# A change to a kernel

A Trainium2 kernel in raw Bass. Each change is traced through the code before it is run; then its result is given, and at the end why.

## The inputs

From the reference program:

~~~python
D_MODEL = 1024
BATCH = 1
SEQ = 512
DEPTH = 2
HEAD_DIM = 64
N_HEADS = D_MODEL // HEAD_DIM
N_MIXERS = 4
GROUP_HEADS = N_HEADS // N_MIXERS
GROUP_WIDTH = GROUP_HEADS * HEAD_DIM
D_FF = 4 * D_MODEL
NORM_EPS = 1e-6
Q_BLOCK = 128
NEG_INF = -1e30
FORCE = 1e30
TINY = 1e-30
N_BUCKETS = 32
MAX_DISTANCE = 128
N_BIAS_HEADS = 3 * GROUP_HEADS
MOBA_BLOCK = 256
MOBA_TOPK = 3
MOBA_Q_CHUNK = 64
NSA_KV_DIM = HEAD_DIM
CMP_LEN = 32
CMP_STRIDE = 16
CMP_HIDDEN = 256
SLC_LEN = 64
SLC_TOPN = 4
WINDOW = 512
DIFF_HALF = HEAD_DIM // 2
SPLIT_SIZES = ((GROUP_WIDTH,) * 3
               + (GROUP_WIDTH,) * 3
               + (GROUP_WIDTH,)
               + (NSA_KV_DIM,) * 6
               + (3 * GROUP_HEADS,)
               + (GROUP_WIDTH,) * 3)
D_IN = sum(SPLIT_SIZES)
D_FF_2 = 2816
D_POOL = 256
POOL_WINDOWS = (2, 4, 8, 16)
POOL_GROUP = D_POOL // len(POOL_WINDOWS)
D_CONV = 256
CONV_WIDTH = 3
NA_HEADS = 8
NA_HEAD_DIM = 64
D_NA = NA_HEADS * NA_HEAD_DIM
def setup_inputs(seed=0):
    out = dict(first_inputs(seed))
    for name, value in second_inputs(seed + 1).items():
        if name != "x":
            out[name + "_2"] = value
    return out
def setup_inputs(seed=0):
    import zlib
    import numpy as np
    out = dict(_drawn_inputs(seed))
    spreads = {}
    factors = {'cmp_pos_k': 23.094,
     'cmp_pos_v': 3.044,
     'diff_lambda': 15.2,
     'pool_scale_2': 3.249,
     'rpb_2': 64.0}
    for name, (base, spread) in spreads.items():
        noise = np.random.default_rng([zlib.crc32(name.encode()), seed]).standard_normal(out[name].shape)
        drawn = base * np.exp(spread * noise) if base else spread * noise
        out[name] = jnp.asarray(drawn.astype(out[name].dtype))
    for name, factor in factors.items():
        out[name] = (out[name] * factor).astype(out[name].dtype)
    return out
~~~

## The kernel

This version passes the check below. Parts that the changes do not touch are left out, as marked.

~~~python
import math
from collections import namedtuple
from contextlib import ExitStack
import numpy as np
import concourse.bass as bass
from concourse import mybir
ALU = mybir.AluOpType
ACT = mybir.ActivationFunctionType
AX = mybir.AxisListType
F32 = mybir.dt.float32
F32R = mybir.dt.float32r
P = 128
DEPTH = 2
SEQ = 512
D_MODEL = 1024
NT = SEQ // P
NC = D_MODEL // P
HEAD = 64
# ... lines 19 to 33 left out
DIFF_HALF = HEAD // 2
# ... lines 35 to 55 left out
SLOTS = 4
BLOCKS_AT = 12 * SEQ
PIECE = NC * P
# ... lines 59 to 72 left out
GP_SETUP = NC // 2
# ... lines 74 to 77 left out
GP_NA = GP_FFN
# ... lines 79 to 99 left out
STATS = 8
# ... lines 101 to 165 left out
def emit(nc, x_in, weights, const_in, bucket_in, par1_in, par2_in, table_in, rpb_in, out):
    with ExitStack() as ctx:
        def sb(name, shape, dtype=F32):
            return ctx.enter_context(nc.sbuf_tensor(name, shape, dtype))
        def sem(name):
            return ctx.enter_context(nc.semaphore(name))
        bias_rows = nc.dram_tensor("bias_rows", (12, SEQ + P), F32, kind="Internal").ap()
        bias_scratch = nc.dram_tensor("bias_scratch", (12, P, SEQ + P), F32, kind="Internal").ap()
        xT = sb("xT", [P, NC, SEQ])
# ... lines 175 to 177 left out
        opH = sb("opH", [P, NC, SEQ], F32R)
        opL = sb("opL", [P, NC, SEQ], F32R)
        wraw = sb("wraw", [P, SLOTS, PIECE])
        wH = sb("wH", [P, SLOTS, PIECE], F32R)
# ... lines 182 to 188 left out
        with ExitStack() as blocks_ctx:
            blocks_ctx.enter_context(nc.sbuf_tensor("below_blocks", [P, BLOCKS_AT], F32))
            blk = blocks_ctx.enter_context(nc.sbuf_tensor("blk", [P, CMP_LEN, 2 * HEAD], F32R))
            blkH, blkL = blk[:, :, 0:HEAD], blk[:, :, HEAD:2 * HEAD]
        with ExitStack() as scaled_ctx:
            scaled_ctx.enter_context(nc.sbuf_tensor("below_scaled", [P, 16 * SEQ], F32))
            scaledL = scaled_ctx.enter_context(nc.sbuf_tensor("scaledL", [P, NC, SEQ], F32R))
        big = sb("big", [P, 32 * SEQ])
        rows = sb("rows", [P, 2, SEQ])
# ... lines 198 to 202 left out
        with ExitStack() as centre_ctx:
            centre = centre_ctx.enter_context(nc.sbuf_tensor("centre", [P, SEQ], F32R))
# ... lines 205 to 211 left out
        ident, ones = c("ident"), c("ones")
# ... lines 213 to 275 left out
        chunk_squares = space[:, 28:30, :]
        stat = rows[:, 1, :]
        square_sum, variance = space[:, 30, :], space[:, 31, :]
# ... lines 279 to 293 left out
        eps_norm, eps_ln, one_col = bit(1), bit(1), bit(1)
# ... lines 295 to 302 left out
        def bank(name):
            return ctx.enter_context(nc.psum_tensor(name, [P, SEQ], F32))
        acc = [bank("acc0"), bank("acc1")]
        scp = [bank("score0"), bank("score1")]
        trp = [bank("trans0"), bank("trans1")]
        outp, spare = bank("outp"), bank("spare")
        w_loaded = [sem(f"w_loaded{s}") for s in range(SLOTS)]
        pieces_done, half_streamed = sem("pieces_done"), sem("half_streamed")
        evacuated = [sem("evacuated0"), sem("evacuated1")]
        const_rest = sem("const_rest")
        const_loaded, table_loaded = sem("const_loaded"), sem("table_loaded")
        x_loaded = [sem(f"x_loaded{t}") for t in range(NT)]
        par_loaded, rpb_loaded = sem("par_loaded"), sem("rpb_loaded")
        split_done, high_done = sem("split_done"), sem("high_done")
        op_raw, op_hi, op_lo = sem("op_raw"), sem("op_hi"), sem("op_lo")
# ... lines 318 to 325 stand in the diff
        pe_end, act_end, dve_end, pool_end = sem("pe_end"), sem("act_end"), sem("dve_end"), sem("pool_end")
        x_turned, vec_ready, vec_copied, tab_set = (sem("x_turned"), sem("vec_ready"), sem("vec_copied"),
                                                            sem("tab_set"))
        scaled_hi, scaled_lo, out_done = sem("scaled_hi"), sem("scaled_lo"), sem("out_done")
        squared, summed, rstd_ready = sem("squared"), sem("summed"), sem("rstd_ready")
        chunk_squared, square_added = sem("chunk_squared"), sem("square_added")
        stat_ready, ln_stat_ready = sem("stat_ready"), sem("ln_stat_ready")
        ln_summed, ln_squared, ln_var, ln_rstd, ln_scaled = (
            sem("ln_summed"), sem("ln_squared"), sem("ln_var"), sem("ln_rstd"), sem("ln_scaled"))
# ... lines 335 to 337 left out
        bias_loaded = [None if a is None else sem(f"bias_loaded{n}") for n, a in enumerate(stage_bias)]
# ... lines 339 to 361 left out
        def settle(eng, *waits):
            waits = [(s, eng.compute_val(value)) for s, value in waits]
            eng.wait_ge(const_loaded, 16)
            for s, value in waits:
                eng.wait_ge(s, value)
        def begin(eng, stage):
            settle(eng, *[(end, stage) for end in (pe_end, act_end, dve_end, pool_end)])
        def finish(eng, end):
            eng.drain().then_inc(end, 1)
        out_banks = [acc + trp, [spare, outp, scp[1], scp[0]]]
        def out_rows(half, t):
            return big[:, (2 * t + half) * SEQ:(2 * t + half + 1) * SEQ]
        def x_bank(t, half):
# ... lines 375 to 380 stand in the diff
            return bank[:, :].rearrange("p (k s) -> p k s", k=SLOTS)
        @block.sync
        def _(sp):
            first = CONST["neg_rows"][1]
            sp.dma_start(const[:, 0:first], const_in[:, 0:first]).then_inc(const_loaded, 16)
            def piece(offset, width, slot, split):
                if split is not None:
                    sp.wait_ge(split_done, split)
# ... lines 389 to 391 left out
            for t in range(NT):
                if t < SLOTS - 1:
                    piece(t * size, PIECE, t, None)
                sp.dma_start(big[:, t * D_MODEL:(t + 1) * D_MODEL], x_in[t * P:(t + 1) * P, :]).then_inc(x_loaded[t], 16)
# ... lines 396 to 402 left out
            for n in range(SLOTS, 6 * SLOTS):
# ... lines 404 to 407 left out
                elif n >= 2 * SLOTS and n % 2 == 0:
# ... lines 409 to 413 left out
            for n, r_gu in zip(PARTS2, R_GU):
# ... lines 415 to 429 left out
            for half, t, copied in [(0, t, (out_copied[0], t + 1)) for t in range(NT)] + [
# ... lines 431 to 433 left out
                cols = slice(half * SEQ, (half + 1) * SEQ)
                sp.dma_start(out[t * P:(t + 1) * P, cols], out_rows(half, t)).then_inc(stored, 16)
            sp.wait_ge(stored, 2 * NT * 16)
        @block.tensor
        def _(pe):
            def product(slot, rnd, accum, n=NC, hi=opH, lo=opL, ready=None):
                pe.wait_ge(split_done, rnd * SLOTS + slot + 1)
# ... lines 441 to 447 left out
                mm.then_inc(pieces_done, 1)
            def group(j, rnd, gp, n=NC, hi=opH, lo=opL, ready=None):
                pe.wait_ge(evacuated[j % 2], gp + j // 2)
                product(j, rnd, acc[j % 2], n, hi, lo, ready)
            def four(rnd, gp, n=NC, hi=opH, lo=opL, ready=None):
                for j in range(SLOTS):
                    group(j, rnd, gp, n, hi, lo, ready if j == 0 else None)
# ... lines 455 to 458 left out
            def first_groups(n, rnd, gp, banks, folded=None):
                for j in range(2):
                    pe.wait_ge(evacuated[j], gp)
                pe.wait_ge(split_done, rnd * SLOTS + len(banks))
                for k in range(NC):
                    pe.wait_ge(op_hi, n * NC + (k + 1))
                    w = slice(k * P, (k + 1) * P)
                    for j, bank in enumerate(banks):
                        pe.matmul(bank[:, :], wH[:, j, w], opH[:, k, :], start=k == 0, stop=False)
                        if j != folded:
                            pe.matmul(bank[:, :], wL[:, j, w], opH[:, k, :], start=False, stop=False)
                for j, bank in enumerate(banks):
                    for k in range(NC):
                        pe.wait_ge(op_lo, n * NC + (k + 1))
                        mm = pe.matmul(bank[:, :], wH[:, j, k * P:(k + 1) * P], opL[:, k, :],
                                       start=False, stop=k == NC - 1)
                    mm.then_inc(pieces_done, 1)
            def centred_group(d, rounds, gp, n, hi, lo, m):
                rnd, slot, accum = rounds + d // SLOTS, d % SLOTS, acc[d % 2][:, :]
                pe.wait_ge(evacuated[d % 2], gp + d // 2)
                pe.wait_ge(split_done, rnd * SLOTS + (slot + 1))
                for k in range(n):
                    w = slice(k * P, (k + 1) * P)
                    pe.matmul(accum, wH[:, slot, w], hi[:, k, :], start=k == 0, stop=False)
                    pe.matmul(accum, wH[:, slot, w], lo[:, k, :], start=False, stop=False)
                    pe.matmul(accum, wL[:, slot, w], hi[:, k, :], start=False, stop=False)
                    if d == 2 and k == n - 4:
                        pe.wait_ge(evacuated[0], gp + 1)
                        pe.matmul(scp[0][:, :], ones, xT[:, 0, :], start=True, stop=True).then_inc(centre_summed, 1)
                if d == 2:
                    pe.wait_ge(centre_ready, m + 1)
                    pe.matmul(scp[1][:, :], share[:, :], centre[:, :], start=True, stop=True
                              ).then_inc(centre_out, 1)
                pe.matmul(accum, share[:, :], centre[:, :], start=False, stop=True).then_inc(pieces_done, 1)
# ... lines 493 to 499 stand in the diff
                keep_warm(rnd, 3)
                pe.wait_ge(last_squared, last)
                pe.matmul(scp[0][:, :], ones, last_square, start=False, stop=True).then_inc(summed, 1)
                keep_warm(rnd, 13)
                finish(pe, pe_end)
# ... lines 505 to 515 stand in the diff
                    pass
            def half_of(a, hh):
                return a[HEAD * hh:HEAD * (hh + 1)]
            def q_tile(hh, t, q=qT):
                return half_of(q, hh)[:, t * P:(t + 1) * P]
            def v_head(hh, v=v_nat):
                return lambda j: v[:, j, HEAD * hh:HEAD * (hh + 1)]
            def three(accum, slot, w, k, first, last, hi=opH, lo=opL):
                pe.matmul(accum, wH[:, slot, w], hi[:, k, :], start=first, stop=False)
                pe.matmul(accum, wH[:, slot, w], lo[:, k, :], start=False, stop=False)
                return pe.matmul(accum, wL[:, slot, w], hi[:, k, :], start=False, stop=last)
            def attention(layer):
                at = layer * MAPS1
                done, gp = layer * (ROUNDS1 * SLOTS), layer * GPS1 + GP_SETUP
                def open_piece(name):
                    m = A_BANK[name]
                    pe.wait_ge(evacuated[m % 2], gp + m // 2)
                    pe.wait_ge(split_done, done + (A_AT[name] + 1))
                    return A_AT[name] % SLOTS, acc[m % 2][:, :]
                def piece(name, cuts=(2, 5, NC - 1)):
                    slot, to = open_piece(name)
                    order = MIX_ORDER if name == STREAM[-1] else range(NC)
                    for n, k in enumerate(order):
                        mm = three(to, slot, slice(k * P, (k + 1) * P), k, n == 0, n == NC - 1)
                        if n == NC - 1:
                            mm.then_inc(pieces_done, 1)
                        elif name == STREAM[-1] and n == OUT_A - 1:
# ... lines 543 to 548 left out
                def landed(name):
                    m = A_BANK[name]
                    pe.wait_ge(evacuated[m % 2], gp + (m // 2 + 1))
# ... lines 552 to 559 left out
                def compress(n):
                    slot = A_AT[f"C{n}"] % SLOTS
                    pe.wait_ge(split_done, done + (A_AT[f"C{n}"] + 1))
# ... lines 563 to 568 left out
                    mm.then_inc(pieces_done, 1)
# ... lines 570 to 695 left out
                def out_group(d, order, first_block, first_piece, m):
                    pe.wait_ge(evacuated[m % 2], gp + m // 2)
                    for n, k in enumerate(order):
                        block = first_block + n
                        index = R_ATT * SLOTS + first_piece + block // NC
                        if block % NC == 0 or n == 0:
                            pe.wait_ge(split_done, done + (index + 1))
# ... lines 703 to 706 left out
                        if block % NC == NC - 1:
                            mm.then_inc(pieces_done, 1)
# ... lines 709 to 743 left out
            def na_piece(layer, n):
                pe.wait_ge(evacuated[n % 2], layer * GPS2 + (GP_B2 + GP_NA + n // 2))
                pe.wait_ge(split_done, layer * (ROUNDS2 * SLOTS) + ((ROUND_B2 + ROUND_NA) * SLOTS + n + 1))
                slot, accum = n % SLOTS, acc[n % 2][:, :]
                for k in range(NC):
# ... lines 749 to 752 left out
                    if k == NC - 1:
                        mm.then_inc(pieces_done, 1)
# ... lines 755 to 761 left out
            def neighbourhood(layer):
# ... lines 763 to 765 left out
                gp = layer * GPS2 + (GP_B2 + GP_NA)
                def scores(u):
# ... lines 768 to 770 left out
                    if t == 0:
                        for name in (f"q{pair}", f"k{pair}"):
                            pe.wait_ge(evacuated[NA_AT[name] % 2], gp + (NA_AT[name] // 2 + 1))
# ... lines 774 to 842 left out
            def turn_x(t):
                pe.wait_ge(x_loaded[t], 16)
                for k in range(NC):
                    half = k // SLOTS
                    if t >= 2 and k % SLOTS == 0:
                        pe.wait_ge(evacuated[half], t - 1)
# ... lines 849 to 876 left out
            for layer in range(DEPTH):
# ... lines 878 to 882 left out
                pe.matmul(scp[0][:, :], ones, stat, start=True, stop=True).then_inc(summed, 1)
# ... lines 884 to 909 left out
            for k in range(NC):
                half = k // SLOTS
                pe.wait_ge(out_ready, max(k + 1, half * (SLOTS + 2)))
                for t in range(NT):
                    mm = pe.transpose(out_banks[half][t][:, k % SLOTS * P:(k % SLOTS + 1) * P],
                                      xT[:, k, t * P:(t + 1) * P], ident)
# ... lines 916 to 918 left out
        def _(act):
            def copy(to, src, scale=1.0):
                return act.activation(to, src, ACT.Copy, scale=scale)
            def power(rs, src, scale, eps, n_ready):
                act.activation(rs, src, ACT.Ln, scale=scale, bias=eps)
                act.drain()
                act.activation(rs, rs, ACT.Exp, scale=-0.5).then_inc(n_ready, 1)
            def op_high(src, k, n=None):
                if n is not None:
                    act.wait_ge(op_raw, n * NC + k + 1)
                copy(opH[:, k, :], src[:, k, :]).then_inc(op_hi, 1)
            def norm(n):
                act.wait_ge(summed, n + 1)
                power(rows[:, 0, :], scp[0][:, :], 1.0 / D_MODEL, eps_norm, rstd_ready)
# ... lines 933 to 935 left out
            def centred_squares(m, gp, rounds):
                def next_high(d):
                    rnd, slot = rounds + d // SLOTS, d % SLOTS
                    act.wait_ge(w_loaded[slot], rnd * 16 + 32)
                    act.wait_ge(pieces_done, rnd * SLOTS + (slot + 1))
                    copy(wH[:, slot, :], wraw[:, slot, :]).then_inc(next_rounded, 1)
                next_high(0)
                next_high(1)
                act.wait_ge(centre_summed, m + 1)
                copy(centre[:, :], scp[0][:, :], -1.0 / P).then_inc(centre_ready, 1)
                next_high(2)
                for k in range(NC):
                    if 3 <= k < NC - 1:
# ... lines 949 to 971 stand in the diff
                finish(act, act_end)
            def load_t5(to, head, heads, loaded):
                act.dma_start(to, bass.AP(bias_scratch.tensor, head * (P * (SEQ + P)) + (P - 1),
                                          [[SEQ + P - 1, P], [P * (SEQ + P), heads], [1, SEQ]])
                              ).then_inc(loaded, 16)
            def load_stage_bias(stage):
                first = {0: HEADS, 4: 2 * HEADS, 6: 0}[stage // 2 * 2]
                load_t5(stage_bias[stage], first + stage % 2 * 2, 2, bias_loaded[stage])
            def attention(layer):
                at = layer * MAPS1
                done = layer * (ROUNDS1 * SLOTS)
                def high_for(n):
                    slot = n % SLOTS
                    settle(act, (w_loaded[slot], layer * (ROUNDS1 * 16) + (n // SLOTS * 16 + 32)),
                           (pieces_done, done + (n + 1)))
                    copy(wH[:, slot, :], wraw[:, slot, :]).then_inc(high_done, 1)
                def out_of(name):
                    m = A_BANK[name]
                    act.wait_ge(pieces_done, done + (A_AT[name] + 1))
                    scale = 1.0
                    if name[0] == "v":
                        to = vT
                    elif name[0] in "qk":
                        core = int(name[1])
                        to = cores[core]["qk".index(name[0])]
                        if name[0] == "q":
                            scale = (DIFF_HALF if core in (2, 3) else HEAD) ** -0.5
                    elif name[0] == "p":
                        to, scale = side[:, 4 + int(name[1]), :], HEAD ** -0.5
                    else:
                        to = side[:, "cswg".index(name), :]
                    src = trp[m % 2] if name in "wg" else acc[m % 2]
                    copy(to, src[:, :], scale).then_inc(evacuated[m % 2], 1)
                    if name[0] == "v":
                        act.drain().then_inc(v_ready, 1)
                def values_by_key(core):
                    act.wait_ge(v_turned, layer * 6 + (core + 1))
                    copy(flat2(cores[core][2]), spare[:, :]).then_inc(v_copied, 1)
# ... lines 1010 to 1021 left out
                act.activation(gates, outp[:, :].rearrange("p (t g) -> p t g", t=NT)[:, :, 0:12], ACT.Exp,
                               scale=-1.0).then_inc(gate_exp, 1)
# ... lines 1024 to 1030 left out
                act.wait_ge(pieces_done, done + (A_AT["C7"] + 1))
                copy(rows[:, 1, 0:CMP_HIDDEN], scp[0][:, 0:CMP_HIDDEN]).then_inc(hid_out, 1)
# ... lines 1033 to 1040 left out
                act.activation(gt[:, :, 0:N_CMP], gx[:, :, 0:N_CMP], ACT.Square).then_inc(hid_sq, 1)
                act.wait_ge(hid_poly, layer + 1)
                act.activation(gt[:, :, 0:N_CMP], gt[:, :, 0:N_CMP], ACT.Exp,
                               scale=-2.0 * math.sqrt(2.0 / math.pi)).then_inc(hid_exp, 1)
# ... lines 1045 to 1071 left out
                def exponential(u):
                    x, pb = UNITS[u], 2 * SLOT_OF[u]
                    width = tiles_of(x)
                    if x.kind == "stick":
# ... lines 1076 to 1083 left out
                        act.activation(t, t, ACT.Ln, bias=one_col).then_inc(exped, 2)
# ... lines 1085 to 1104 left out
                def mix_high(n):
# ... lines 1106 to 1108 left out
                    elif n == OUT_A:
                        act.wait_ge(pieces_done, done + R_ATT * SLOTS)
# ... lines 1111 to 1114 left out
                    copy(opH[:, k, :], mixT[:, k, :]).then_inc(mix_hi, 1)
                for i in range(N_STEPS):
# ... lines 1117 to 1137 left out
                    for pair in range(PAIRS):
                        if i == LAST[4 + pair] + 4:
                            act.wait_ge(stage_read, layer * STAGES_A + (5 + pair))
                            act.activation(rows[:, 0, :], mixT[:, 6 + pair, :], ACT.Square).then_inc(df_sq, 1)
# ... lines 1142 to 1166 left out
            def neighbourhood(layer):
                mb = layer * (2 * NA_UNITS) + DEPTH * MAPS1
                tb = layer * (2 * NA_UNITS) + DEPTH * TRS1
                def out_of(n):
                    name = NA_ORDER[n]
                    act.wait_ge(pieces_done, layer * (ROUNDS2 * SLOTS) + ((ROUND_B2 + ROUND_NA) * SLOTS + n + 1))
                    q, kk, _ = na_qkv(int(name[1]))
                    src, done = (outp if n == 2 else acc[n % 2])[:, :], evacuated[n % 2]
                    by_row = src.rearrange("p (r c) -> p r c", r=GRID_H)
                    if name[0] == "q":
                        copy(q.rearrange("p (t r c) -> p r t c", r=GRID_H, t=NT),
                             src.rearrange("p (r t c) -> p r t c", r=GRID_H, t=NT), HEAD ** -0.5).then_inc(done, 1)
                    elif name[0] == "k":
                        copy(kk.rearrange("p (c r) -> p r c", r=GRID_H), by_row).then_inc(done, 1)
                    elif name[0] == "v":
                        copy(vT.rearrange("p (c r) -> p r c", r=GRID_H), by_row).then_inc(done, 1)
                        act.drain().then_inc(v_ready, 1)
                    else:
                        copy(side[:, int(name[1]), :], src).then_inc(done, 1)
                def values_by_key(pair):
                    act.wait_ge(v_turned, layer * NA_PAIRS + (DEPTH * 6 + pair + 1))
                    copy(flat2(na_qkv(pair)[2]), spare[:, :]).then_inc(v_copied, 1)
                def exponential(u):
                    width = NA_KEYS[u % NT]
                    for hh in range(2):
# ... lines 1192 to 1195 left out
                        act.activation(prob[:, m % 4, 0:width], score[:, hh, 0:width], ACT.Exp,
                                       bias=negmax[:, m % STATS:m % STATS + 1], scale=-1.0,
# ... lines 1198 to 1222 left out
            def ffn(stage, rounds, count, m, at, which):
                def gate(r, j, src):
                    settle(act, (pieces_done, r * SLOTS + rounds * SLOTS + 2 * j + 1),
                           *[(evacuated[1], r * 2 + count)][j:])
                    act.activation(evac[:, j, :], src[:, :], ACT.Silu).then_inc(evacuated[0], 1)
# ... lines 1228 to 1250 left out
            for t in range(NT):
                act.wait_ge(x_turned, 2 * t + 1)
                act.activation(x_part(squares, t, 0), by_chunk(x_bank(t, 0)), ACT.Square).then_inc(squared, 1)
                copy(x_part(xT, t, 0), by_chunk(x_bank(t, 0))).then_inc(evacuated[0], 1)
                settle(act, (evacuated[1], t + 1))
                act.activation(x_part(squares, t, 1), x_part(xT, t, 1), ACT.Square).then_inc(squared, 1)
# ... lines 1257 to 1264 left out
            for layer in range(DEPTH):
# ... lines 1266 to 1273 left out
                with act.Fori(0, PARTS1) as part:
                    gps = layer * GPS1 + part * GP_PART1 + (GP_SETUP + GP_MLP)
                    for j in range(PART):
                        settle(act, (evacuated[j % 2], gps + (j // 2 + 1)))
                        act.activation(hidH[:, j, :], evac[:, j % 2, :], ACT.Square).then_inc(relu_ready, 1)
                settle(act, (evacuated[1], layer * GPS1 + (GPS1 + GP_SETUP)))
                act.activation(last_square, xT[:, NC - 1, :], ACT.Square).then_inc(last_squared, 1)
# ... lines 1281 to 1309 left out
        def _(dve):
            def split(rnd, slot):
                dve.wait_ge(w_loaded[slot], rnd * 16 + 32)
                dve.wait_ge(pieces_done, rnd * SLOTS + slot + 1)
                split_piece(slot)
            def split_piece(slot):
                dve.tensor_copy(wH[:, slot, :], wraw[:, slot, :])
                low_part(slot)
            def low_part(slot):
                dve.drain()
                dve.tensor_tensor(wL[:, slot, :], wraw[:, slot, :], wH[:, slot, :].bitcast(F32), ALU.subtract
                                  ).then_inc(split_done, 1)
            def low_parts(src, n):
                for k in range(NC):
                    settle(dve, (op_hi, n * NC + k + 1))
                    dve.tensor_tensor(opL[:, k, :], src[:, k, :], opH[:, k, :].bitcast(F32), ALU.subtract
                                      ).then_inc(op_lo, 1)
            def norm(n, gain, to, at):
                dve.wait_ge(rstd_ready, n + 1)
                for k in range(NC):
                    dve.scalar_tensor_tensor(to[:, k, :], xT[:, k, :], gain[:, k:k + 1], rows[:, 0, :],
                                             ALU.mult, ALU.mult).then_inc(op_raw, 1)
                low_parts(to, at)
            def add_centred(rounds, m, scale):
                def next_low(d):
# ... lines 1335 to 1343 stand in the diff
                        dve.wait_ge(centre_out, m + 1)
                        for k in range(2):
# ... lines 1346 to 1385 stand in the diff
                            dve.wait_ge(out_turned, half * NT + t + 1)
                            dve.tensor_copy(out_rows(half, t), out_banks[half][t][:, :]).then_inc(out_copied[half], 1)
                    return
                for k in range(NC):
                    settle(dve, (op_hi, at * NC + k + 1))
                    dve.scalar_tensor_tensor(opL[:, k, :], xT[:, k, :], biases[k], opH[:, k, :].bitcast(F32),
                                             ALU.add, ALU.subtract).then_inc(op_lo, 1)
            def t5_cols(a, hh, t):
# ... lines 1394 to 1397 left out
            def attention(layer):
                at = layer * MAPS1
                gp = layer * GPS1 + GP_SETUP
                def split_for(n):
                    slot = n % SLOTS
                    dve.wait_ge(high_done, layer * ((R_ATT + R_OUT) * SLOTS) + (n + 1))
                    dve.tensor_tensor(wL[:, slot, :], wraw[:, slot, :], wH[:, slot, :].bitcast(F32), ALU.subtract
                                      ).then_inc(split_done, 1)
                def build_blocks():
                    settle(dve, (evacuated[0], gp + 1))
                    src = side[:, 0, :]
                    dve.tensor_tensor(blocks[:, :, 0:N_CMP],
                                      bass.AP(src.tensor, src.offset, [list(src.ap[0]), [1, CMP_LEN], [CMP_STRIDE, N_CMP]]),
                                      p1("pos").unsqueeze(2).to_broadcast([P, CMP_LEN, N_CMP]), ALU.add)
# ... lines 1412 to 1414 left out
                    diagonal = [(slice(HEAD * kv, HEAD * (kv + 1)), slice(CMP_PAD * kv, CMP_PAD * kv + N_CMP))
# ... lines 1416 to 1420 left out
                    for p, n in diagonal:
                        dve.tensor_tensor(blkL[p, 0:CMP_LEN, n], blocks[p, :, 0:N_CMP],
                                          blkH[p, 0:CMP_LEN, n].bitcast(F32), ALU.subtract)
# ... lines 1424 to 1476 left out
                dve.tensor_tensor(flat(pcg), flat(pcg), spread(cmax), ALU.subtract).then_inc(cmp_shift, 1)
# ... lines 1478 to 1516 left out
                def add_bias(u):
                    x = UNITS[u]
                    width = tiles_of(x)
                    for b in range(2):
                        m = (2 * u + b) % STATS
                        waits = [(scores_ready, at + (2 * u + b + 1))]
                        if x.kind == "stick":
                            if HELD_BY[u] is not None:
                                waits.append((transposed, at + 2 * (HELD_BY[u] + 1)))
                            settle(dve, *waits)
                            dve.tensor_tensor(logits_of(u)[:, b, 0:width], scp[b][:, 0:width],
                                              c("strict")[:, SEQ - width:SEQ], ALU.add).then_inc(biased, 1)
                            continue
                        if x.kind == "nsa" and x.part == 0:
                            waits.append((sel_ready, layer * (2 * PAIRS * NT) + (2 * (x.pair * NT + x.t) + b + 1)))
                            bias = sel_bias[:, b, 0:width]
                        else:
                            bias = t5_cols(stage_bias[x.stage], x.part if x.kind == "diff" else b, x.t)
# ... lines 1535 to 1538 left out
                        settle(dve, *waits)
                        dve.tensor_tensor_reduce(ring[:, 2 * SLOT_OF[u] + b, 0:width], scp[b][:, 0:width], bias, -1.0, 3e38,
                                                 ALU.add, ALU.min, negmax[:, m:m + 1]).then_inc(biased, 1)
                def weigh(u):
# ... lines 1543 to 1545 left out
                    if x.kind == "stick":
# ... lines 1547 to 1555 left out
                        dve.tensor_tensor(z, t, z, ALU.add).then_inc(sb_arg, 1)
# ... lines 1557 to 1610 left out
                def add_group(group):
# ... lines 1612 to 1614 left out
                    else:
                        dve.wait_ge(pieces_done, layer * (ROUNDS1 * SLOTS) + R_ATT * SLOTS + (group // 2 + 1))
                    dve.tensor_tensor(xT[:, d, :], acc[m % 2][:, :], xT[:, d, :], ALU.add).then_inc(evacuated[m % 2], 1)
# ... lines 1618 to 1669 left out
            def neighbourhood(layer):
                mb = layer * (2 * NA_UNITS) + DEPTH * MAPS1
                tb = layer * (2 * NA_UNITS) + DEPTH * TRS1
                gp = layer * GPS2 + (GP_B2 + GP_NA)
                def split_for(n):
                    split(layer * ROUNDS2 + (ROUND_B2 + ROUND_NA + n // SLOTS), n % SLOTS)
                def landed(name):
                    n = NA_AT[name]
                    dve.wait_ge(evacuated[n % 2], gp + (n // 2 + 1))
                def add_bias(u):
# ... lines 1680 to 1682 left out
                    bias = (first_bias, inner_bias, last_bias)[part]
                    for hh in range(2):
# ... lines 1685 to 1690 left out
                        settle(dve, *waits)
# ... lines 1692 to 1745 left out
            def add_tile(rounds, r, j, scale):
                dve.wait_ge(pieces_done, r * SLOTS + rounds * SLOTS + j + 1)
                tile = r * SLOTS + j
                x = xT[:, tile, :] if isinstance(tile, int) else xT[:, bass.ds(tile, 1), :].rearrange("p a s -> p (a s)")
                if scale is None:
                    ins = dve.tensor_tensor(x, acc[j % 2][:, :], x, ALU.add)
                else:
                    ins = dve.scalar_tensor_tensor(x, x, scale, acc[j % 2][:, :], ALU.mult, ALU.add)
                ins.then_inc(evacuated[j % 2], 1)
# ... lines 1755 to 1766 left out
            def ffn(stage, rounds, silu, m, which, at, par_at=None):
                def hidden(r, j, src):
                    split(r + rounds, 2 * j)
                    dve.wait_ge(silu_ready, silu + r * 2 + j + 1)
                    dve.wait_ge(pieces_done, r * SLOTS + rounds * SLOTS + 2 * j + 2)
                    dve.scalar_tensor_tensor(raw[:, j, :], src[:, :], 0.5, evac[:, j, :], ALU.mult,
                                             ALU.mult).then_inc(evacuated[1], 1)
# ... lines 1774 to 1804 left out
            for t in range(NT):
# ... lines 1806 to 1809 left out
                dve.tensor_copy(x_part(xT, t, 1), by_chunk(x_bank(t, 1))).then_inc(evacuated[1], 1)
# ... lines 1811 to 1813 left out
            for layer in range(DEPTH):
# ... lines 1815 to 1825 left out
                with dve.Fori(0, PARTS1) as part:
                    rounds = layer * ROUNDS1 + part * R_PART1 + ROUND_MLP
                    tiles = layer * (PARTS1 * PART) + part * PART
                    for j in range(PART):
                        waits = [(pieces_done, rounds * SLOTS + (j + 1)), (rstd_ready, layer * 2 + 2)]
                        if j >= 2:
                            waits.append((relu_ready, tiles + (j - 1)))
                        settle(dve, *waits)
                        dve.scalar_tensor_tensor(evac[:, j % 2, :], acc[j % 2][:, :], 0.0, rows[:, 0, :],
                                                 ALU.max, ALU.mult).then_inc(evacuated[j % 2], 1)
# ... lines 1836 to 1862 left out
        def _(pool):
# ... lines 1864 to 1883 left out
            def window_means(i):
# ... lines 1885 to 1893 left out
                at, done = 0, 0
# ... lines 1895 to 1911 left out
            for layer in range(DEPTH):
# ... lines 1913 to 1923 left out
                for u, x in enumerate(UNITS):
# ... lines 1925 to 1928 left out
                    for hh in range(2):
# ... lines 1930 to 1934 left out
                        settle(pool, *waits)
                        pool.tensor_tensor(
# ... lines 1937 to 1939 left out
                            ALU.add).then_inc(sel_ready, 1)
                gps = layer * GPS1 + GP_SETUP
                for k in range(1, NC):
                    settle(pool, (chunk_squared, layer * NC + (k + 1)))
                    pool.tensor_tensor(stat, stat, chunk_squares[:, k % 2, :], ALU.add).then_inc(square_added, 1)
# ... lines 1945 to 1951 left out
            for layer in range(DEPTH):
# ... lines 1953 to 1958 left out
                gp = layer * GPS2 + (GP_B2 + GP_NA)
# ... lines 1960 to 2018 left out
def _pieces(inputs):
# ... lines 2020 to 2026 left out
    for l in range(DEPTH):
        w = g["w_in"][l]
        def cols(i, pair):
# ... lines 2030 to 2032 left out
        both = np.concatenate([g[n][l].reshape(CMP_LEN, HEAD, CMP_HIDDEN).transpose(1, 0, 2)
                               for n in ("cmp_k_w1", "cmp_v_w1")], 0)
# ... lines 2035 to 2137 left out
~~~

## The check

Each version is built for the chip and then run in the instruction-level simulator with its race detector on. The run must end, and the outputs must be finite and agree with the reference within bounds. A version can fail by a data race, a semaphore race, a deadlock, NaN or inf, wrong values, a read of memory that it has not written, or a refusal by the build. The simulator fills memory that was never written with NaN and refuses most reads of bytes that still belong to an earlier tile.

## Change 1, to the kernel above

~~~diff
--- before.py
+++ after.py
@@ -318,8 +318,8 @@
         last_squared, next_rounded = sem("last_squared"), sem("next_rounded")
         centre_summed, centre_ready, centre_out, first_centred = (
             sem("centre_summed"), sem("centre_ready"), sem("centre_out"), sem("first_centred"))
-        squares_added, ln_total, mean_squared, var_ready = (
-            sem("squares_added"), sem("ln_total"), sem("mean_squared"), sem("var_ready"))
+        squares_added, half_added, tail_squared, mean_squared, var_ready = (
+            sem("squares_added"), sem("half_added"), sem("tail_squared"), sem("mean_squared"), sem("var_ready"))
         hid_ready, relu_ready = sem("hid_ready"), sem("relu_ready")
         bias_stored = [sem(f"bias_stored{n}") for n in range(3)]
         rows_stored, t5_loaded, stored = sem("rows_stored"), sem("t5_loaded"), sem("stored")
@@ -375,6 +375,8 @@
             return (acc, trp)[t % 2][half]
         def x_part(a, t, half):
             return a[:, half * SLOTS:(half + 1) * SLOTS, t * P:(t + 1) * P]
+        halves = (slice(0, SEQ // 2), slice(SEQ // 2, SEQ))
+        var_banks = (scp[1], spare)
         def by_key(bank, n):
             return bank[:, 0:n * P].rearrange("p (j s) -> p j s", s=P)
         def by_chunk(bank):
@@ -493,7 +495,7 @@
             def keep_warm(rnd, count):
                 pe.wait_ge(split_done, rnd * SLOTS + 1)
                 for _ in range(count):
-                    pe.matmul(spare[:, :], wH[:, 0, 0:P], wH[:, 0, 0:SEQ], start=True, stop=True)
+                    pe.matmul(outp[:, :], wH[:, 0, 0:P], wH[:, 0, 0:SEQ], start=True, stop=True)
             def norm(n, last, rnd):
                 settle(pe, (stat_ready, n))
                 pe.matmul(scp[0][:, :], ones, stat, start=True, stop=False)
@@ -505,11 +507,18 @@
             def layer_norm(m, rnd, gp):
                 settle(pe, (ln_stat_ready, m + 1))
                 pe.matmul(scp[0][:, :], ones, stat, start=True, stop=False)
-                settle(pe, (evacuated[1], gp + NC // 2))
-                pe.matmul(scp[0][:, :], ones, xT[:, NC - 1, :], start=False, stop=True).then_inc(ln_summed, 1)
-                settle(pe, (ln_total, m + 1))
-                pe.matmul(scp[1][:, :], ones, square_sum, start=True, stop=True).then_inc(ln_var, 1)
-                keep_warm(rnd, 13)
+                pe.wait_ge(squares_added, (m + 1) * (NC - 1))
+                for half, bank in zip(halves, var_banks):
+                    pe.matmul(bank[:, half], ones, square_sum[:, half], start=True, stop=False)
+                for half, added in zip(halves, ((half_added, m + 1), (evacuated[1], gp + NC // 2))):
+                    settle(pe, added)
+                    mm = pe.matmul(scp[0][:, half], ones, xT[:, NC - 1, half], start=False, stop=half is halves[1])
+                mm.then_inc(ln_summed, 1)
+                for n, (half, bank) in enumerate(zip(halves, var_banks)):
+                    pe.wait_ge(tail_squared, 2 * m + (n + 1))
+                    pe.matmul(bank[:, half], ones, chunk_squares[:, (NC - 1) % 2, half], start=False, stop=True
+                              ).then_inc(ln_var, 1)
+                keep_warm(rnd, 7)
                 finish(pe, pe_end)
             def rest_of(fill):
                 for _ in fill:
@@ -949,23 +958,36 @@
                         next_high(k)
                     if k < 2:
                         act.wait_ge(first_centred, m + 1)
+                    elif k == NC - 1:
+                        act.wait_ge(squares_added, m * (NC - 1) + (k - 1))
+                        for half, added in zip(halves, ((half_added, m + 1), (evacuated[1], gp + NC // 2))):
+                            settle(act, added)
+                            act.activation(chunk_squares[:, k % 2, half], xT[:, k, half], ACT.Square
+                                           ).then_inc(tail_squared, 1)
+                        break
                     else:
                         settle(act, (evacuated[k % 2], gp + (k // 2 + 1)), (squares_added, m * (NC - 1) + (k - 1)))
                     act.activation(chunk_squares[:, k % 2, :], xT[:, k, :], ACT.Square).then_inc(ln_squared, 1)
             def layer_norm(m, at, which):
                 act.wait_ge(ln_summed, m + 1)
-                act.activation(variance, scp[0][:, :], ACT.Square, scale=1.0 / D_MODEL).then_inc(mean_squared, 1)
-                act.wait_ge(var_ready, m + 1)
-                power(rows[:, 0, :], variance, 1.0, eps_ln, ln_rstd)
+                for half in halves:
+                    act.activation(variance[:, half], scp[0][:, half], ACT.Square, scale=1.0 / D_MODEL
+                                   ).then_inc(mean_squared, 1)
+                for n, half in enumerate(halves):
+                    act.wait_ge(var_ready, 2 * m + (n + 1))
+                    power(rows[:, 0, half], variance[:, half], 1.0, eps_ln, ln_rstd)
                 biases = [p2("ln_b")[:, which * NC + k:which * NC + k + 1] for k in range(NC)]
                 if m == 3 * DEPTH - 1:
                     for k in range(NC):
-                        act.wait_ge(ln_scaled, m * NC + k + 1)
+                        act.wait_ge(ln_scaled, m * (NC + 1) + (k + 2))
                         act.activation(xT[:, k, :], xT[:, k, :], ACT.Identity, bias=biases[k]).then_inc(out_ready, 1)
                     return
+                act.wait_ge(ln_scaled, m * (NC + 1) + 1)
+                act.activation(opH[:, 0, halves[0]], xT[:, 0, halves[0]], ACT.Identity, bias=biases[0])
                 for k in range(NC):
-                    act.wait_ge(ln_scaled, m * NC + k + 1)
-                    act.activation(opH[:, k, :], xT[:, k, :], ACT.Identity, bias=biases[k]).then_inc(op_hi, 1)
+                    act.wait_ge(ln_scaled, m * (NC + 1) + (k + 2))
+                    cols = halves[1] if k == 0 else slice(0, SEQ)
+                    act.activation(opH[:, k, cols], xT[:, k, cols], ACT.Identity, bias=biases[k]).then_inc(op_hi, 1)
                 for k in range(NC):
                     act.wait_ge(op_lo, at * NC + k + 1)
                     act.activation(xT[:, k, :], xT[:, k, :], ACT.Identity, bias=biases[k])
@@ -1335,9 +1357,23 @@
                     dve.wait_ge(next_rounded, m * (NC - 1) + (d + 1))
                     dve.tensor_tensor(wL[:, d % SLOTS, :], wraw[:, d % SLOTS, :], wH[:, d % SLOTS, :].bitcast(F32),
                                       ALU.subtract).then_inc(split_done, 1)
+                def add_last():
+                    dve.wait_ge(pieces_done, rounds * SLOTS + NC)
+                    for half, added in zip(halves, (half_added, evacuated[1])):
+                        x, out_sum = xT[:, NC - 1, half], acc[(NC - 1) % 2][:, half]
+                        if scale is None:
+                            ins = dve.tensor_tensor(x, out_sum, x, ALU.add)
+                        else:
+                            ins = dve.scalar_tensor_tensor(x, x, scale, out_sum, ALU.mult, ALU.add)
+                        ins.then_inc(added, 1)
                 for d in range(NC):
+                    if d == NC - 1:
+                        next_low(NC - 2)
                     if d >= 3:
                         add_square(m, d - 1)
+                    if d == NC - 1:
+                        add_last()
+                        break
                     add_tile(rounds, d // SLOTS, d % SLOTS, scale)
                     if d == 2:
                         dve.drain()
@@ -1346,40 +1382,38 @@
                             ins = dve.tensor_tensor(xT[:, k, :], scp[1][:, :], xT[:, k, :], ALU.add)
                         ins.then_inc(first_centred, 1)
                         next_low(2)
-                        dve.wait_ge(ln_squared, m * NC + 2)
+                        dve.wait_ge(ln_squared, m * (NC - 1) + 2)
                         dve.tensor_tensor(square_sum, chunk_squares[:, 0, :], chunk_squares[:, 1, :], ALU.add
                                           ).then_inc(squares_added, 2)
                     if d < NC - 2 and d != 2:
                         next_low(d)
-                add_square(m, NC - 1, ln_total)
-                next_low(NC - 2)
-            def add_square(m, k, done=None):
+            def add_square(m, k):
                 dve.drain()
-                dve.wait_ge(ln_squared, m * NC + (k + 1))
+                dve.wait_ge(ln_squared, m * (NC - 1) + (k + 1))
                 dve.tensor_tensor(square_sum, square_sum, chunk_squares[:, k % 2, :], ALU.add
-                                  ).then_inc(done or squares_added, 1)
+                                  ).then_inc(squares_added, 1)
             def layer_norm(m, which, at):
                 gains = [p2("ln_g")[:, which * NC + k:which * NC + k + 1] for k in range(NC)]
                 biases = [p2("ln_b")[:, which * NC + k:which * NC + k + 1] for k in range(NC)]
                 def centre(k):
                     dve.scalar_tensor_tensor(xT[:, k, :], scp[0][:, :], -1.0 / D_MODEL, xT[:, k, :], ALU.mult, ALU.add)
-                def scale(k):
-                    dve.scalar_tensor_tensor(xT[:, k, :], xT[:, k, :], gains[k], rows[:, 0, :], ALU.mult, ALU.mult
+                def scale(k, cols):
+                    dve.scalar_tensor_tensor(xT[:, k, cols], xT[:, k, cols], gains[k], rows[:, 0, cols], ALU.mult, ALU.mult
                                              ).then_inc(ln_scaled, 1)
-                dve.wait_ge(mean_squared, m + 1)
-                dve.wait_ge(ln_var, m + 1)
-                dve.scalar_tensor_tensor(variance, scp[1][:, :], 1.0 / D_MODEL, variance, ALU.mult, ALU.subtract
-                                         ).then_inc(var_ready, 1)
-                ahead = 3 if m == 3 * DEPTH - 1 else 2
-                for k in range(ahead):
+                for n, (half, bank) in enumerate(zip(halves, var_banks)):
+                    dve.wait_ge(mean_squared, 2 * m + (n + 1))
+                    dve.wait_ge(ln_var, 2 * m + (n + 1))
+                    dve.scalar_tensor_tensor(variance[:, half], bank[:, half], 1.0 / D_MODEL, variance[:, half],
+                                             ALU.mult, ALU.subtract).then_inc(var_ready, 1)
+                centre(0)
+                dve.drain()
+                for n, half in enumerate(halves):
+                    dve.wait_ge(ln_rstd, 2 * m + (n + 1))
+                    scale(0, half)
+                for k in range(1, NC):
                     centre(k)
-                dve.drain()
-                dve.wait_ge(ln_rstd, m + 1)
-                for k in range(NC):
-                    scale(k)
-                    if k + ahead < NC:
-                        centre(k + ahead)
-                        dve.drain()
+                    dve.drain()
+                    scale(k, slice(0, SEQ))
                 if m == 3 * DEPTH - 1:
                     for half in range(2):
                         for t in range(NT if half == 0 else 2):
~~~

### Trace

1. The diff, in order.
 - Semaphores: `ln_total` goes; `half_added` and `tail_squared` come.
 - `halves` = columns 0:256 and 256:512; `var_banks` = `scp[1]`, `spare`.
 - `keep_warm` writes `outp` instead of `spare`.
 - PE `layer_norm`: `square_sum` goes into the two variance banks early, chunk 7 of `xT` is added to `scp[0]` in halves, the chunk 7 squares are added in halves, and 7 warm matmuls replace 13.
 - ACT `centred_squares`: chunk 7 is squared in halves on `tail_squared`.
 - ACT `layer_norm`: `mean_squared`, `var_ready` and `ln_rstd` count two per m; `ln_scaled` counts NC+1 per m; `opH` chunk 0 is written in halves.
 - DVE `add_centred`: `add_last` in halves, with `next_low(6)` moved before the last add_square; `ln_squared` base becomes NC-1.
 - DVE `layer_norm`: variance in halves, `ahead` removed, centre and scale of each chunk done together.

2. `squares_added`. Per m it gets 2 at d=2, then `add_square` k=2..6 at d=3..7, one each: 7 = NC-1. PE waits `(m + 1) * (NC - 1)`, so it sees all seven chunks. ACT at k=7 waits m*7+6, which is reached by add_square(5), the last reader of `chunk_squares[:, 1, :]`. Both close.

3. `ln_squared`. ACT increments it for k=0..6, seven per m, and breaks at k=7. DVE waits m*7+2 at d=2 and m*7+(k+1) up to m*7+7. Exact. `tail_squared` gets 2 per m against waits 2m+1 and 2m+2. `half_added` gets 1 per m against m+1. The second half of `add_last` increments `evacuated[1]` once, as `add_tile` did for d=7, so gp+4 still holds.

4. Can `next_low(6)` before `add_last` deadlock? It waits `next_rounded` m*7+7. ACT `next_high(6)` runs at k=6, before the square of chunk 6, and waits `pieces_done` rounds*4+7, which is group 6. ACT's earlier square k=5 needs `evacuated[1]` gp+3 and `squares_added` m*7+4, both given by d=5. The slot 2 reload needs only `next_low(2)`. No cycle. `add_last` waits rounds*4+8, the same value as `add_tile(rounds, 1, 3)`.

5. Is the variance sum complete, and are the banks free? `square_sum` holds chunks 0..6 and the tail matmuls add chunk 7 with start=False into the same columns, after each bank's own start=True. `scp[1]` was last read by DVE at d=2, before the instructions that raise `squares_added`. `spare` was already written by `keep_warm` in this phase. While DVE reads `scp[1]` or `spare`, PE warms into `outp`, a different bank. Of DVE's two variance reads, the tail matmul to `spare` can overlap only the read of `scp[1]`. Closed.

6. `scp[0]` before centring. Both halves are written before `.then_inc(ln_summed, 1)`. ACT reads it twice, then DVE `centre(0)` reads it after `mean_squared` 2m+2, so ACT is finished with the bank. The halves of `variance` go ACT write, DVE update after `mean_squared`, ACT read after `var_ready`. Matching counts throughout.

7. `ln_scaled`: two increments for chunk 0, then seven: 9 per m. ACT waits m*9+1 for the first half of chunk 0, m*9+2 for the second, and m*9+9 for k=7. Chunk k is always scaled by m*9+(k+2). The `opH` first half carries no increment, but the second half follows on ACT's FIFO queue, and `op_hi` rises with it. Each `centre(k)` is followed by `dve.drain()` before its scale, so that same-engine read-after-write is covered.

8. What did the removed `ahead` guarantee? In the last norm, m == 5, it was 3. The old loop issued centre(0..2), then scale(k) followed by centre(k+3). So centre(7), the last read of `scp[0]`, was issued after scale(4) and before scale(5). The new loop is
 `for k in range(1, NC): centre(k); dve.drain(); scale(k, ...)`.
 Here centre(6) comes after scale(5), and centre(7) after scale(6).

9. Who reuses `scp[0]`? `out_banks = [acc + trp, [spare, outp, scp[1], scp[0]]]`, so half 1, t=3 is `scp[0]`. PE's final loop is
 `pe.wait_ge(out_ready, max(k + 1, half * (SLOTS + 2)))`
 and then, over t, `pe.transpose(out_banks[half][t][:, ...], ...)`. Run by hand:
 - k=0..3: half 0, banks acc and trp, waits 1..4. Harmless.
 - k=4: half 1, wait max(5, 6) = 6; transposes into `spare`, `outp`, `scp[1]`, then `scp[0][:, 0:128]`.
 - k=5: wait 6; k=6: wait 7; k=7: wait 8.

10. What does `out_ready` = 6 prove now? ACT increments it for k=0..5, the last after `ln_scaled` 5*9+7 = 52. That is two increments for chunk 0 and five for chunks 1..5, so scale(5) is complete. It says nothing of centre(6) and centre(7), both `dve.scalar_tensor_tensor(xT[:, k, :], scp[0][:, :], ...)`. In the old order, scale(5) followed centre(7) on DVE's FIFO queue, so the 6 was exactly the guard for this bank. The new order breaks it.

11. Does anything else hold PE back? The k=4 transposes need only `out_ready` 6 and PE's own order. No printed wait stands between the `for t` line and `pe.transpose`. The lines left out follow the transpose. The `finish` barrier of the norm on PE comes before this loop, and a DVE `dve_end` could matter only if PE waited on it. The printed loop waits on `out_ready` alone, and a full barrier on DVE there would leave the overlap guard `half * (SLOTS + 2)` without purpose. DVE's output copies, which wait `out_turned`, come after all its centring, so they order nothing here.

12. Consequence. PE may write columns 0:128 of `scp[0]` while centre(6) or centre(7) still has to read all 512 columns. After scale(5), DVE has centre(6), drain, scale(6), centre(7) left. ACT needs one activation and PE three transposes per chunk before the `scp[0]` write. These are of similar length, so centre(7) at least is likely to overlap or follow it. The Trainium skill's page on PSUM also calls a TensorE write beside a VectorE read on one bank and quadrant a collision, and says a semaphore must guard the bank. No order exists here in any case.

13. Other reuse in that loop: `spare` and `scp[1]` were read by the DVE variance steps before scale(0), so 6 covers them. `outp` is written only by PE's own warm matmuls in this phase. `scp[0]` is the only exposed bank. For m<5 no output transpose follows directly, and DVE reaches the next stage before the bank is reused.

14. Weighing: the counts of steps 2 to 7 are consistent and no cycle was found. The one fault is the missing order of the PE transposes into `scp[0]`, first at k=4, t=3, against DVE centre(6) and centre(7) in the final norm. The race detector should report this before any comparison of values. The forecast is a data race on a PSUM bank.

Verdict before the run: it fails with a data race (chance of passing: 5 in 100).

### Result

The version failed with a data race.

~~~text
PsumBankConflict: PSUM bank conflict (core 0): PE WRITE(score0) and the earlier DVE READ(score0) both use PSUM bank 2, partitions 0-31, and nothing orders them: the earlier instruction is DVE instruction #3138 and engine PE is only synchronized with DVE instructions through #3135.
Prior Instruction I-22369 : DVE TensorScalarPtr out=[dt.float32@xT_set+3584:[[4096, 128], [1, 512]]] in=[dt.float32@score0_set:[[512, 128], [1, 512]], -0.0009765625, dt.float32@xT_set+3584:[[4096, 128], [1, 512]]] op0=AluOpType.mult reverse0=False op1=AluOpType.add reverse1=False apply_transpose=False is_tensor_scalar_addr=False is_scalar_tensor_tensor=True is_tensor_tensor_scan=False negate_second_output=False 
Current Instruction I-12931 :  PE Matmult out=[dt.float32@score0_set:[[512, 128], [1, 128]]] in=[dt.float32@const_set:[[2180, 128], [1, 128]], dt.float32@xT_set+2432:[[4096, 128], [1, 128]]] start_tensor_calc=True stop_tensor_calc=True is_transpose=True tile_size=(128, 128) tile_position=(0, 0) 
Prior Instruction Traceback:
  File 
~~~

## Trying a fix

Steps 8 to 12 found it: the PE write at `xT_set+2432` is k=4, t=3; DVE #3138 at `xT_set+3584` is `centre(7)`, beyond #3135. Only `out_ready` 8, after `scale(7)`, covers that read. Raising PE's wait to 8 keeps the new DVE order.

~~~diff
--- before.py
+++ after.py
@@ -919,5 +919,5 @@
             for k in range(NC):
                 half = k // SLOTS
-                pe.wait_ge(out_ready, max(k + 1, half * (SLOTS + 2)))
+                pe.wait_ge(out_ready, max(k + 1, half * NC))
                 for t in range(NT):
                     mm = pe.transpose(out_banks[half][t][:, k % SLOTS * P:(k % SLOTS + 1) * P],
~~~

`out_ready` 8 follows `ln_scaled` 54, hence `scale(7)`, which DVE issues after `centre(7)` and a drain. The last reader of `scp[0]` is then done. ACT raises all eight counts without needing an output transpose, so no cycle arises, and half 0 keeps its waits 1 to 4. The remaining risk is a value error or a later conflict in left-out output lines that the stop hid; the earlier norms ran past this point. Chance of passing: 91 in 100.

The patched version passed the check.

The run confirms that with a wait of 8 the transposes into `scp[0]` are ordered after `centre(7)`; it was not run on a chip. The fault is cured, with more order than needed: at k = 4 the transposes into `spare`, `outp` and `scp[1]` also wait, so half 1 loses its overlap with the last chunks' scaling and bias. A wait of 8 for t = 3 alone would also do, untested.

## Why change 1 failed

A count guards a bank only if the bank's last read precedes the event counted. Before the change `ahead` = 3 put `centre(7)` between `scale(4)` and `scale(5)`, so `out_ready` 6 covered every read of `scp[0]`. The Trainium skill's PSUM page gives the rule: a TensorE write meeting a VectorE read on one bank and quadrant raises an error and can corrupt the read. A chip is exposed whenever the two overlap; not run.

The trace in hindsight. The forecast was right, and by the right cause: steps 8 to 10 decided it.

Step 5's "`spare` was already written by `keep_warm` in this phase" holds only of the kernel before the change: the changed `keep_warm` writes `outp[:, :]`, and the first write to `spare` now comes earlier in `layer_norm`, after `squares_added`, so that sentence does not show `spare` free. The patched version has the same use of `spare`, and the check raised nothing there.

Step 13's "DVE reaches the next stage before the bank is reused" for m < 5 rests on left-out lines, and step 11 partly on a guess about the purpose of the wait. The result settles step 11: PE had no later order with DVE. The counts of steps 2, 3 and 7 stand, and the patched version keeps them.

To carry over. When a loop of producer steps is reordered, find each wait elsewhere whose number relied on the old order, such as a bank reuse guarded by a later step's count, and recount which reads that value now proves finished.
